# A change to a kernel

A Trainium2 kernel in raw Bass. Each change is traced through the code before it is run; then its result is given, and at the end why.

## The inputs

From the reference program:

~~~python
D_MODEL = 1024
BATCH = 1
SEQ = 256
DEPTH = 2
DEC_BATCH = 8
DEC_SEQ = 1
PAST_LEN = 2048
PAGE_SIZE = 128
D_CONV = D_MODEL // 2
CONV_W = 3
RET_HEADS = 4
RET_DK = 128
RET_DV = 128
D_RET = RET_HEADS * RET_DK
RET_CHUNK = 128
ROPE_BASE = 10000.0
D_FF = 3584
N_EXPERTS = 8
TOP_K = 2
D_EXPERT = 3584
D_PLE = 256
EPS = 1e-6
N_IN = 3 * D_CONV + 4 * D_RET + 2 * D_MODEL
N_DENSE = (DEPTH + 1) // 2
N_MOE = DEPTH // 2
kernel_name = "hybrid_conv_retention_moe_decoder_step"
_drawn_inputs = setup_inputs
def setup_inputs(seed: int = 0) -> dict:
    key = jax.random.key(seed)
    ks = jax.random.split(key, 32)
    f32 = jnp.float32
    nrm = lambda k, shape, scale: jax.random.normal(k, shape, f32) * scale
    gain = lambda k, shape: 1.0 + 0.02 * jax.random.normal(k, shape, f32)
    return {
        "x_prompt": nrm(ks[0], (BATCH, SEQ, D_MODEL), 1.0),
        "x_sample": nrm(ks[1], (DEC_BATCH, DEC_SEQ, D_MODEL), 1.0),
        "state_conv": nrm(ks[2], (DEPTH, DEC_BATCH, CONV_W - 1, D_CONV), 1.0),
        "state_ret": nrm(ks[3], (DEPTH, DEC_BATCH, RET_HEADS, RET_DK, RET_DV), 0.1),
        "p_prompt": nrm(ks[4], (DEPTH, BATCH, SEQ, D_PLE), 1.0),
        "p_sample": nrm(ks[5], (DEPTH, DEC_BATCH, DEC_SEQ, D_PLE), 1.0),
        "norm_mix_g": gain(ks[6], (DEPTH, D_MODEL)),
        "w_in": nrm(ks[7], (DEPTH, D_MODEL, N_IN), D_MODEL ** -0.5),
        "conv_w": nrm(ks[8], (DEPTH, CONV_W, D_CONV), CONV_W ** -0.5),
        "w_conv_out": nrm(ks[9], (DEPTH, D_CONV, D_MODEL), D_CONV ** -0.5),
        "w_ret_out": nrm(ks[10], (DEPTH, RET_HEADS * RET_DV, D_MODEL), (RET_HEADS * RET_DV) ** -0.5),
        "w_o": nrm(ks[11], (DEPTH, D_MODEL, D_MODEL), D_MODEL ** -0.5),
        "norm_ffn_g": gain(ks[12], (DEPTH, D_MODEL)),
        "w_dense_gu": nrm(ks[13], (N_DENSE, D_MODEL, 2 * D_FF), D_MODEL ** -0.5),
        "w_dense_down": nrm(ks[14], (N_DENSE, D_FF, D_MODEL), D_FF ** -0.5),
        "w_router": nrm(ks[15], (N_MOE, D_MODEL, N_EXPERTS), D_MODEL ** -0.5),
        "w_exp_gu": nrm(ks[16], (N_MOE, N_EXPERTS, D_MODEL, 2 * D_EXPERT), D_MODEL ** -0.5),
        "w_exp_down": nrm(ks[17], (N_MOE, N_EXPERTS, D_EXPERT, D_MODEL), D_EXPERT ** -0.5),
        "norm_ple_g": gain(ks[18], (DEPTH, D_MODEL)),
        "w_ple": nrm(ks[19], (DEPTH, D_PLE, D_MODEL), D_PLE ** -0.5),
        "w_ple_gate": nrm(ks[20], (DEPTH, D_MODEL, D_MODEL), D_MODEL ** -0.5),
        "norm_final_g": gain(ks[21], (D_MODEL,)),
    }
def setup_inputs(seed=0):
    import zlib
    import numpy as np
    out = dict(_drawn_inputs(seed))
    spreads = {}
    factors = {'norm_ple_g': 5.186, 'norm_final_g': 2.73}
    for name, (base, spread) in spreads.items():
        noise = np.random.default_rng([zlib.crc32(name.encode()), seed]).standard_normal(out[name].shape)
        drawn = base * np.exp(spread * noise) if base else spread * noise
        out[name] = __import__('jax').numpy.asarray(drawn.astype(out[name].dtype))
    for name, factor in factors.items():
        out[name] = (out[name] * factor).astype(out[name].dtype)
    return out
~~~

## The kernel

This version passes the check below. Parts that the changes do not touch are left out, as marked.

~~~python
import numpy as np
import concourse.bass as bass
from concourse import mybir
from contextlib import ExitStack
D = 1024
SEQ = 256
NB = 8
T = SEQ + NB
KT = D // 128
DC = 512
NH = 4
DK = 128
DR = NH * DK
# ... lines 14 to 17 left out
EPS = 1e-6
PAST = 2048
TT = 88
CH = 2048
RAW, CAST = 6, 3
AHEAD = 2
RING = 3
LINE = 0
C_ID, C_ONE, C_CENT = 0, 128, 256
C_COS, C_SIN = 384, 384 + T
C_DEC = C_SIN + T
C_KD = C_DEC + NH * SEQ
C_EYE24 = C_KD + NH * 2
# ... lines 31 to 37 left out
GAMMA = [1.0 - 2.0 ** (-5.0 - h) for h in range(NH)]
def constants():
# ... lines 40 to 42 left out
    c[:, C_CENT:C_CENT + 128] = np.eye(128) - 1.0 / DK
    half = DK // 2
    inv = (10000.0 ** (-np.arange(half) / half)).astype(np.float32)
    pos = np.concatenate([np.arange(SEQ), np.full(NB, PAST)]).astype(np.float32)
# ... lines 47 to 52 left out
    l = np.arange(SEQ)[None, :]
    s = DK ** -0.5
    for h in range(NH):
        lg = float(np.log(np.float32(GAMMA[h])))
        d = np.where(l >= m, np.exp(np.maximum(l - m, 0) * lg), 0.0) * s
        c[:, C_DEC + h * SEQ:C_DEC + (h + 1) * SEQ] = d
        for i in range(2):
            c[:, C_KD + 2 * h + i] = np.exp((SEQ - 1 - 128 * i - m[:, 0]) * lg) * s
# ... lines 61 to 99 left out
GAIN = {0: 0, 3: 8, 1: 16, 4: 24, 2: 32, 5: 40, 6: 48}
CONVW = 56
def program(nc, A, O):
# ... lines 103 to 106 left out
    with es:
        def sb(name, shape, dt=F32):
            return es.enter_context(nc.sbuf_tensor(name, shape, dt))
        def sem(name):
            return es.enter_context(nc.semaphore(name))
# ... lines 112 to 127 left out
        ub = sb("ub", [128, 4, 2 + SEQ])
        us = sb("us", [128, 4, NB])
# ... lines 130 to 137 left out
        scr = nc.alloc_sbuf_tensor_at("scr", [128, 20 * T], F32, offset=fr_at + 8 * T * 4)
# ... lines 139 to 143 left out
        PS = es.enter_context(nc.psum_tensor("PS", [128, 8, 512], F32))
        ident = con[:, C_ID:C_ID + 128]
        ones = con[:, C_ONE:C_ONE + 128]
        centre = con[:, C_CENT:C_CENT + 128]
        cos = con[:, C_COS:C_COS + T]
        sin = con[:, C_SIN:C_SIN + T]
        dec = con[:, C_DEC:C_DEC + NH * SEQ].rearrange("p (h l) -> p h l", h=NH)
# ... lines 151 to 165 left out
        def pg_tile(l, j):
            return pgt[:, j, :] if l == 0 else zt[:, 8 + j, :]
        xtok = z[:, 0:3 * D].rearrange("p (t f) -> p t f", t=3)
        praw = scr[:, 0:4 * T].rearrange("p (k t) -> p k t", k=4)
        CBt, CCt, CHt = zt[:, 0:4, :], zt[:, 4:8, :], zt[:, 8:12, :]
        Qt, Kt, Vt, Gt = zt[:, 12:16, :], zt[:, 16:20, :], zt[:, 20:24, :], zt[:, 24:28, :]
        rtmp = scr[:, 0:4 * T].rearrange("p (h t) -> p h t", h=4)
        ktok, vtok = scr[:, 0:256], scr[:, 256:512]
        sc = scr[:, 512:896]
        vd = fr[0:24, 8 * T + 896:8 * T + 1920].rearrange("p (b e) -> p b e", b=8)
        kraw = scr[0:24, 896:1024]
        kst = fr[0:24, 8 * T + 1920:8 * T + 2048]
        kst128 = fr[:, 8 * T + 1920:8 * T + 2048]
        vd128 = fr[:, 8 * T + 896:8 * T + 1920].rearrange("p (b e) -> p b e", b=8)
# ... lines 180 to 186 stand in the diff
        PG_BANK = (0, 1, 2, 4, 5, 6, 1, 2)
        PW1 = TB[1]["pw"]
        PW_BANK = ((PW1 - 3) % RING, (PW1 - 2) % RING)
        TOKL_BANK = (5, 6, (PW1 - 1) % RING)
        TOKENS = [(t, h) for h in range(2) for t in range(3)]
        def pw_bank(p):
            return PW_BANK[(p - PW1) % 2] if PW1 <= p < PW1 + 8 else p % RING
# ... lines 194 to 200 stand in the diff
        actT_h, actT_l = fr[:, act_at:act_at + 512], fr[:, act_at + 512:act_at + 1024]
        z_skip = (LINE - z_at) % 512 // 4
        gx = z[:, 3072 + z_skip:3072 + z_skip + D]
        hsum = scr[0:TT, 960:960 + 3 * D].rearrange("p (t f) -> p t f", t=3)
        NROW = 3 * TT + 128
        hrow = nc.dram_tensor("normed_rows", (3 * TT, D), F32, kind="Internal").ap()
        yrow = nc.dram_tensor("expert_rows", (NROW, D), F32, kind="Internal").ap()
        ys = z[:, 4096 + z_skip:4096 + z_skip + D]
        gh, gl = xh[:, 64:64 + D], xl[:, 0:D]
        yh, yl = xh[:, 64 + D:64 + 2 * D], xl[:, D:2 * D]
        sel = ph[0:TT, 0:2, :].rearrange("p a t -> p (a t)")[:, 0:384].rearrange("p (i s) -> p i s", i=3)
        selT = pl[:, 0, :]
        sgm, aam = z[:, z_skip:z_skip + 512], z[:, z_skip + 512:z_skip + 1024]
        rt = z[0:TT, 1600:2200]
# ... lines 215 to 233 left out
        pool_chain, dve_chain = sem("pool_chain"), sem("dve_chain")
        sq_ready, stat_ready, root_ready, rstd_ready = (sem("sq_ready"), sem("stat_ready"),
                                                        sem("root_ready"), sem("rstd_ready"))
        u_ready, y_conv, a32, a_hi, a_lo = (sem("u_ready"), sem("y_conv"), sem("a32"), sem("a_hi"),
                                            sem("a_lo"))
        cbt_ready, cout_sent = sem("cbt_ready"), sem("cout_sent")
        rope_ready, bank3_ready, vT_ready, ktok_ready, vtok_ready = (
            sem("rope_ready"), sem("bank3_ready"), sem("vT_ready"), sem("ktok_ready"), sem("vtok_ready"))
        score_ready, sc_ready, so_ready, so_sent = (
            sem("score_ready"), sem("sc_ready"), sem("so_ready"), sem("so_sent"))
        kv_outer, s_new = sem("kv_outer"), sem("s_new")
        s_in = [sem("s_in0"), sem("s_in1")]
        s_sent = [sem("s_sent0"), sem("s_sent1")]
# ... lines 247 to 254 stand in the diff
        psig = sem("psig")
        wr_hi, wr_lo = sem("wr_hi"), sem("wr_lo")
        tokh_ready, tokl_ready, tokh_done, tokl_done = (sem("tokh_ready"), sem("tokl_ready"),
                                                        sem("tokh_done"), sem("tokl_done"))
        logit_ready, route_act, route_dve, rank_ready, routed = (
            sem("logit_ready"), sem("route_act"), sem("route_dve"), sem("rank_ready"), sem("routed"))
        sel_ready, gath_ready, gx_left, gx_right = (sem("sel_ready"), sem("gath_ready"), sem("gx_left"),
                                                    sem("gx_right"))
        gT_ready, gh_done, gl_done = sem("gT_ready"), sem("gh_done"), sem("gl_done")
        zero_done, yrow_out, sidx_done, ys_done, ys_sent = (sem("zero_done"), sem("yrow_out"), sem("sidx_done"),
                                                                   sem("ys_done"), sem("ys_sent"))
        gone_done, row_done = sem("gone_done"), sem("row_done")
        acc_in, accT_ready, acc_added = sem("acc_in"), sem("accT_ready"), sem("acc_added")
# ... lines 268 to 283 left out
        epsb = sb("epsb", [128, 1])
# ... lines 285 to 291 left out
        scrt = scr[:, :].rearrange("p (t c) -> p t c", c=T)
# ... lines 293 to 447 left out
        def _(pool):
            n_chain = [0]
            def link(ins):
                n_chain[0] += 1
                ins.then_inc(pool_chain, 1)
                pool.wait_ge(pool_chain, n_chain[0])
            def squares(norm):
                tiles = KT
                for j in range(tiles):
                    pool.wait_ge(*x_at(norm, j))
                    if j == 0:
                        pool.wait_ge(stat_ready, turn_of(norm))
                        link(pool.tensor_tensor(sacc[:, :], x[:, 0, :], x[:, 0, :], ALU.mult))
                    else:
                        link(pool.tensor_tensor(sq[:, :], x[:, j, :], x[:, j, :], ALU.mult))
# ... lines 463 to 466 left out
                        else:
                            link(ins)
            def sums(norm):
                tiles = {0: 4, 6: 6}.get(norm, KT)
                for j in range(1, tiles):
# ... lines 472 to 479 left out
                    else:
                        link(ins)
# ... lines 482 to 485 left out
            for l in range(DEPTH):
# ... lines 487 to 502 left out
                pool.tensor_tensor(ub[:, :, 2:2 + SEQ], CCt[:, :, 0:SEQ], CHt[:, :, 0:SEQ], ALU.mult).then_inc(u_ready, 1)
                pool.tensor_tensor(us[:, :, :], CCt[:, :, SEQ:T], CHt[:, :, SEQ:T], ALU.mult).then_inc(u_ready, 1)
# ... lines 505 to 509 left out
                pool.tensor_copy(cbt[:, :, 0:2], ub[:, :, SEQ:SEQ + 2]).then_inc(pad_done, 1)
# ... lines 511 to 518 left out
                pool.tensor_copy(sq[:, 96:192].rearrange("p (h c b) -> p h c b", h=NH, c=3),
                                 Vt[:, :, SEQ:T].unsqueeze(2).to_broadcast([128, NH, 3, NB])).then_inc(kv_rows, 1)
# ... lines 521 to 523 left out
                for h in range(NH):
# ... lines 525 to 527 left out
                    if h + 2 < NH:
# ... lines 529 to 531 left out
                pool.wait_ge(oc_ready, l + 1)
                pool.tensor_tensor(rtmp, Qt, Qt, ALU.mult).then_inc(osq_ready, 1)
                pool.wait_ge(gsilu_ready, l + 1)
                pool.tensor_tensor(Qt, Qt, Gt, ALU.mult).then_inc(og_ready, 1)
# ... lines 536 to 545 left out
            for c in range(4):
                pool.dma_start(yrow.rearrange("(p a) f -> p a f", p=98)[:, :, 256 * c:256 * c + 256],
                               sq[0:98, 0:256].unsqueeze(1).to_broadcast([98, 4, 256])).then_inc(yrow_out, 16)
# ... lines 549 to 586 left out
        def dense_act(act, cast, root, split_x):
# ... lines 588 to 594 left out
            def hi(q, pos, turns=0):
                act.wait_ge(f_act, 1 + q + 3 * turns)
                dst = frt[:, ds(turns * 6 + 2 * pos, 2), :]
                nc.scalar.activation(dst, ffn_tiles(q)[2], ACT.Copy).then_inc(f_hi, 1)
# ... lines 599 to 619 left out
        def ple_act(act, cast, root, split_x, square, l, turns=0):
# ... lines 621 to 626 left out
            def final_tile(j):
                act.wait_ge(*x_at(6, j))
                nc.scalar.activation(xg_tile(j), x[:, j, :], ACT.Copy,
                                     scale=vec[:, GAIN[6] + j:GAIN[6] + j + 1]).then_inc(xg_done, 1)
# ... lines 631 to 664 left out
        def moe_act(act, cast, root, split_x, square, take_pw):
            b = CB[1]["ffn"]
            def token(n):
                tile, h = TOKENS[n]
                act.wait_ge(tokh_ready, n + 1)
                nc.scalar.activation(htok_h[:, tile, 512 * h:512 * h + 512],
                                     PS[0:TT, 3 + n % 2, :], ACT.Copy).then_inc(tokh_done, 1)
# ... lines 672 to 680 left out
            nc.scalar.activation(rt[:, 0:3], PS[0:TT, 7, 24:27], ACT.Abs_reciprocal_sqrt, bias=epsb[0:TT, :],
                                 scale=1.0 / D).then_inc(route_act, 1)
# ... lines 683 to 686 left out
            nc.scalar.activation(htok_l[:, tile, 512 * h:512 * h + 512],
                                 PS[0:TT, TOKL_BANK[2], :], ACT.Copy).then_inc(tokx_done, 1)
# ... lines 689 to 694 left out
            def gathered():
                act.wait_ge(gath_ready, 1)
                nc.scalar.activation(gx[:, 0:512], PS[:, 5, :], ACT.Copy).then_inc(gx_left, 1)
            def turned(it):
                for i in range(2):
                    act.wait_ge(gT_ready, it * 2 + i + 1)
                    nc.scalar.activation(gh[:, 512 * i:512 * i + 512], PS[:, 5 + i, :], ACT.Copy).then_inc(gh_done, 1)
            def gate(m):
                act.wait_ge(g_ready, m + 1)
                nc.scalar.activation(sgm, PS[:, 2, :], ACT.Silu, scale=srs[:, 0:1]).then_inc(sg_done, 1)
            def hi(m):
                act.wait_ge(aT_ready, m + 1)
                nc.scalar.activation(actT_h, PS[:, 4, :], ACT.Copy).then_inc(aTh_done, 1)
            def hi_half(m, i):
                act.wait_ge(aT_ready, m + 1)
                cols = slice(256 * i, 256 * i + 256)
                nc.scalar.activation(actT_h[:, cols], PS[:, 4, cols], ACT.Copy).then_inc(aTh_done, 1)
            def row_outputs(it):
                act.wait_ge(y_ready, it + 1)
                after(act, ys_sent, it * 16)
                for i in range(2):
                    nc.scalar.activation(ys[:, 512 * i:512 * i + 512], PS[:, i, :], ACT.Copy,
                                         scale=sgate[:, 0:1]).then_inc(ys_done, 1)
# ... lines 718 to 747 left out
            nc.scalar.activation(rt[0:1, 232:233], epsb[0:1, :], ACT.Silu)
# ... lines 749 to 766 left out
            for i in range(2):
                act.wait_ge(*((y_ready, last + 1) if i else (y_left, 1)))
                nc.scalar.activation(yh[:, 512 * i:512 * i + 512], PS[:, i, :], ACT.Copy,
                                     scale=sgate[:, 0:1]).then_inc(yh_done, 1)
# ... lines 771 to 778 left out
        def slot_chunk(b, s):
            return (b["conv"] if s < 2 else b["gate"] - 2) + s
# ... lines 781 to 783 left out
        def _(act):
            def cast(c, turns=0):
                act.wait_ge(raw_landed[c % RAW], 16 * (c // RAW + 1) + 16 * turns)
                if not (isinstance(turns, int) and c + RAW * turns < CAST):
                    act.wait_ge(chunk_begun, RAW * turns + c - CAST + 2)
                nc.scalar.activation(whi[:, c % CAST, :], raw[:, c % RAW, :], ACT.Copy).then_inc(hi_done, 1)
            def split_x(norm, tiles=range(KT)):
                for j in tiles:
                    act.wait_ge(*x_at(norm, j))
                    nc.scalar.activation((ph2t if norm == 2 else xht)[:, j, :], x[:, j, :], ACT.Copy,
                                         scale=vec[:, GAIN[norm] + j:GAIN[norm] + j + 1]).then_inc(xh_ready, 1)
# ... lines 795 to 797 left out
            def root(norm):
# ... lines 799 to 802 left out
                nc.scalar.activation(sq_root[:, :], PS[:, 3, 0:T], ACT.Abs_reciprocal_sqrt, bias=epsb[:, :],
                                     scale=1.0 / D).then_inc(root_ready, 1)
            act.dma_start(small[:, :], A["small_tiles"]).then_inc(in_small, 16)
            act.wait_ge(eps_done, 1)
            nc.scalar.activation(sgate[:, :], epsb[:, :], ACT.Copy).then_inc(xh_ready, 1)
# ... lines 808 to 810 left out
            for c, landed in enumerate((raw_half, raw_half2)):
                act.wait_ge(landed, 16)
                nc.scalar.activation(whi[:, c, 0:1024], raw[:, c, 0:1024], ACT.Copy).then_inc(half_hi, 1)
            split_x(0, range(4, 8))
            for c in range(2):
                act.wait_ge(raw_landed[c], 16)
                nc.scalar.activation(whi[:, c, 1024:CH], raw[:, c, 1024:CH], ACT.Copy).then_inc(hi_done, 1)
# ... lines 818 to 820 left out
            nc.scalar.activation(idr[:, :], ident, ACT.Copy).then_inc(idr_done, 1)
            for l in range(DEPTH):
# ... lines 823 to 828 left out
                for i in range(1, 14):
                    if l > 0 or i > 1:
                        cast(b["in"] + i + AHEAD)
                    if l == 0 and i == 5:
                        act.wait_ge(in_p, 16)
                        nc.scalar.activation(ph[:, :, :], praw, ACT.Copy).then_inc(p_hi, 1)
                act.wait_ge(a32, l + 1)
                nc.scalar.activation(fr[:, 0:4 * T], CHt, ACT.Copy).then_inc(a_hi, 1)
                act.wait_ge(rope_ready, 2 * l + 2)
                nc.scalar.activation(sq[:, 0:96].rearrange("p (h c b) -> p h c b", h=NH, c=3),
                                     Kt[:, :, SEQ:T].unsqueeze(2).to_broadcast([128, NH, 3, NB]),
                                     ACT.Copy).then_inc(k_rows, 1)
# ... lines 841 to 847 left out
                for s in range(SLOTS):
                    if s < NH:
                        h = s
                        act.wait_ge(bank3_ready, 6 * l + s + 1)
                        for i in range(2):
                            nc.scalar.activation(ktok[:, 128 * i:128 * i + 128], PS[:, 3, 128 * i:128 * i + 128], ACT.Copy,
                                                 scale=kd[:, 2 * h + i:2 * h + i + 1]).then_inc(ktok_ready, 1)
                        if s == 0:
                            act.wait_ge(kv_zero, l + 1)
                        nc.scalar.activation(kst, PS[0:24, 3, 256:384], ACT.Copy, scale=m1).then_inc(ktok_ready, 1)
                        nc.scalar.activation(kraw, PS[0:24, 3, 256:384], ACT.Copy).then_inc(kraw_ready, 1)
                    if 2 <= s < NH + 2:
                        act.wait_ge(bank3_ready, 6 * l + s + 1)
                        nc.scalar.activation(Qt[:, s - 2, SEQ:T], PS[:, 3, 384:384 + NB], ACT.Copy).then_inc(os_taken, 1)
                    if 1 <= s < NH + 1:
                        act.wait_ge(o_ready, 4 * l + s)
                        nc.scalar.activation(so[:, s - 1, :], PS[:, 5, 384:512], ACT.Copy).then_inc(so_ready, 1)
# ... lines 865 to 874 stand in the diff
                        act.wait_ge(tile_taken, t["conv"])
                    if s < 2:
                        for j in range(4 * s, 4 * s + 4):
                            p = t["conv"] + j
                            act.wait_ge(tile_ready, p + 1)
                            nc.scalar.activation(zt[:, j, :], PS[:, p % RING, 0:T], ACT.Copy).then_inc(tile_taken, 1)
                    if s > 2:
                        sigmoids(s - 1)
                    if s == 4:
                        nc.scalar.activation(Gt, Gt, ACT.Silu).then_inc(gsilu_ready, 1)
                    if s == 8:
                        act.wait_ge(r32, l + 1)
                        nc.scalar.activation(fr[:, 0:4 * T], Qt, ACT.Copy).then_inc(r_hi, 1)
                sigmoids(9)
# ... lines 889 to 891 left out
                def m_round(j):
                    act.wait_ge(m32, 8 * l + j + 1)
                    nc.scalar.activation(frt[:, 8 + j, :], zt[:, j, :], ACT.Copy).then_inc(m_hi, 1)
                def take_pw(j):
                    p = t["pw"] + j
                    act.wait_ge(tile_ready, p + 1)
                    nc.scalar.activation(zt[:, 20 + j, :], PS[:, pw_bank(p), 0:T], ACT.Copy).then_inc(tile_taken, 1)
# ... lines 899 to 902 left out
                for i in range(4):
                    cast(b["o"] + i + AHEAD)
                    if l == 1 and i == 0:
                        act.wait_ge(vtok_ready, 16)
                        nc.scalar.activation(wrh[:, :], wrr[:, :], ACT.Copy).then_inc(wr_hi, 1)
# ... lines 908 to 922 left out
            nc.scalar.activation(frs[:, 0, :], PS[:, 1, 0:3], ACT.Abs_reciprocal_sqrt, bias=epsb[:, :],
                                 scale=1.0 / D).then_inc(root_ready, 1)
            act.wait_ge(frs_ready, 1)
            for i in range(3):
                act.wait_ge(finT_ready, 1)
                nc.scalar.activation(xtok[:, i, 0:512], PS[:, FIN_BANK[i][0], :], ACT.Copy,
                                     scale=frs[:, 1, i:i + 1]).then_inc(out_left, 1)
            act.wait_ge(out_left, 3)
            act.wait_ge(out_right, 3)
            act.dma_start(O["y_sample"][:, 0, :], xtok[128 - NB:128, 2, :]).then_inc(out_sent, 16)
# ... lines 933 to 976 left out
        def ple_dve(dve, v, cast, recip, take, split_x, l, turns=0):
# ... lines 978 to 1022 left out
        def moe_dve(dve, v, cast, recip, take, split_x, link, n_chain, newton):
# ... lines 1024 to 1055 left out
            link(v.tensor_copy(idf[:, :, :], idx[:, :, :]))
            for i in range(2):
                ins = v.tensor_tensor(eq[:, i], iota8.unsqueeze(1).to_broadcast([TT, 3, 8]),
                                      idf[:, :, i:i + 1].to_broadcast([TT, 3, 8]), ALU.is_equal)
# ... lines 1060 to 1067 left out
            link(v.tensor_scalar(posm[:, :, 0:NE], PS[0:TT, 7, 32:56].rearrange("p (t e) -> p t e", t=3),
                                 10000.0, None, ALU.add))
            link(v.tensor_tensor(posm[:, :, 0:NE], posm[:, :, 0:NE], mask, ALU.mult))
            link(v.tensor_scalar(posm[:, :, 0:NE], posm[:, :, 0:NE], -10000.0, None, ALU.add))
# ... lines 1072 to 1079 left out
            link(v.tensor_scalar(rt[:, 232:235], PS[0:TT, 7, 24:27], 1.0 / D, EPS, ALU.mult, ALU.add))
            newton(rg[:, :, 0], rt[:, 232:235], rt[:, 0:3])
            link(v.tensor_tensor(dif, top[:, :, 0:2], top[:, :, 0:1].to_broadcast([TT, 3, 2]), ALU.subtract))
            v.tensor_tensor(dif, dif, rg[:, :, 0:1].to_broadcast([TT, 3, 2]), ALU.mult).then_inc(route_dve, 1)
            link(v.max(cnt[:, 0:8], PS[0:1, 7, 64:72]))
            link(v.tensor_scalar(cnt[:, 8:9], cnt[:, 0:1], 128.5, 1.0, ALU.is_gt, ALU.add))
            link(v.scalar_tensor_tensor(cnt[:, 9:10], cnt[:, 0:1], 256.5, cnt[:, 8:9], ALU.is_gt, ALU.add))
# ... lines 1087 to 1098 left out
            link(v.tensor_tensor(den, ex[:, :, 0], ex[:, :, 1], ALU.add))
            link(v.reciprocal(rden, den))
            link(v.tensor_tensor(gt, ex, rden.unsqueeze(2).to_broadcast([TT, 3, 2]), ALU.mult))
            for i in range(2):
                v.tensor_tensor(gm[:, i], eq[:, i], gt[:, :, i:i + 1].to_broadcast([TT, 3, 8]), ALU.mult).then_inc(dve_chain, 1)
# ... lines 1104 to 1241 left out
        def _(dve):
            v = nc.vector
            n_chain = [0]
            def link(ins):
                n_chain[0] += 1
                ins.then_inc(dve_chain, 1)
                dve.wait_ge(dve_chain, n_chain[0])
            def cast(c, turns=0):
                dve.wait_ge(hi_done, RAW * turns + c + 1)
                v.tensor_tensor(wlo[:, c % CAST, :], raw[:, c % RAW, :],
                                whi[:, c % CAST, :].bitcast(F32), ALU.subtract).then_inc(lo_done, 1)
# ... lines 1253 to 1260 left out
            def newton(y, ms, y0, last=None):
                link(v.tensor_tensor(ms, ms, y0, ALU.mult))
                link(v.scalar_tensor_tensor(ms, ms, -0.5, y0, ALU.mult, ALU.mult))
                if last is None:
                    link(v.scalar_tensor_tensor(y, ms, 1.5, y0, ALU.add, ALU.mult))
                else:
                    v.scalar_tensor_tensor(y, ms, 1.5, y0, ALU.add, ALU.mult).then_inc(last, 1)
            def recip(norm):
                k = turn_of(norm)
                dve.wait_ge(root_ready, k + 1)
                v.tensor_scalar(nwt[:, :], PS[:, 3, 0:T], 1.0 / D, EPS, ALU.mult, ALU.add).then_inc(ms_ready, 1)
                dve.wait_ge(ms_ready, k + 1)
                newton(rstd[:, :], nwt[:, :], sq_root[:, :], rstd_ready)
# ... lines 1274 to 1278 left out
            v.memset(epsb[:, :], EPS).then_inc(eps_done, 1)
# ... lines 1280 to 1307 left out
            for l in range(DEPTH):
# ... lines 1309 to 1322 left out
                def rope(X, half, n):
                    def tab(a, lo):
                        return a[lo:lo + 64, :].unsqueeze(1).to_broadcast([64, 4, T])
                    if half == 0:
                        v.tensor_tensor(rtmp[0:64], X[64:128], tab(sin, 64), ALU.mult).then_inc(dve_chain, 1)
                        n_chain[0] += 1
                        link(v.tensor_tensor(rtmp[64:128], X[0:64], tab(sin, 0), ALU.mult))
                    else:
                        link(v.tensor_tensor(X, X, cos.unsqueeze(1).to_broadcast([128, 4, T]), ALU.mult))
                        v.tensor_tensor(X, X, rtmp, ALU.add).then_inc(rope_ready, 1)
                        dve.wait_ge(rope_ready, n)
                old = cst[:, l, :, :].rearrange("p k (b w) -> p k b w", w=2)
                def conv(tap):
                    for j in range(4):
                        w = vec[:, CONVW + 12 * l + 4 * tap + j:CONVW + 12 * l + 4 * tap + j + 1]
                        yp, ys = CCt[:, j, 0:SEQ], CCt[:, j, SEQ:T]
                        if tap == 2:
                            v.tensor_scalar(yp, ub[:, j, 2:2 + SEQ], w, None, ALU.mult).then_inc(dve_chain, 1)
                            ins = v.tensor_scalar(ys, us[:, j, :], w, None, ALU.mult)
                        else:
                            v.scalar_tensor_tensor(yp, ub[:, j, tap:tap + SEQ], w, yp, ALU.mult, ALU.add).then_inc(dve_chain, 1)
# ... lines 1344 to 1347 left out
                for i in range(13):
# ... lines 1349 to 1355 left out
                    elif i in (9, 10):
                        if l == 0 and i == 9:
                            dve.wait_ge(in_con, 16)
                        rope(Qt, i - 9, 2 * l + 1)
# ... lines 1360 to 1368 left out
                    for n in (2 * s - 4, 2 * s - 3):
                        dve.wait_ge(gsig, 16 * l + n + 1)
                        v.tensor_tensor(zt[:, n, :], zt[:, n, :], gate_tile(n), ALU.mult).then_inc(a_gated, 1)
                for s in range(SLOTS):
                    if 1 <= s < NH + 1:
                        r = 4 * l + s - 1
                        def state(hf):
                            dve.wait_ge(kv_outer, 2 * r + hf + 1)
                            S = St[r % 2][:, 512 * hf:512 * hf + 512]
                            v.scalar_tensor_tensor(S, S, float(np.float32(GAMMA[s - 1])), PS[:, 7, :],
                                                   ALU.mult, ALU.add).then_inc(s_new, 1)
                        dve.wait_ge(s_in[r % 2], 16 * (r // 2 + 1))
                        state(0)
                    if s < NH:
# ... lines 1383 to 1388 stand in the diff
                        dve.wait_ge(vst_ready, 8 * l + 2 * s + 1)
                        v.scalar_tensor_tensor(vst, PS[0:24, 6, 256:384], float(DK ** -0.5), vst.bitcast(F32),
                                               ALU.mult, ALU.subtract).then_inc(vst_ready, 1)
                        dve.wait_ge(vst_ready, 8 * l + 2 * s + 2)
# ... lines 1393 to 1413 stand in the diff
                    if s == 0:
                        dve.wait_ge(a32, l + 1)
                    if s == 9:
                        dve.wait_ge(r32, l + 1)
                        dve.wait_ge(r_hi, l + 1)
                        v.tensor_tensor(fr[:, 4 * T:8 * T].rearrange("p (k t) -> p k t", k=4), Qt,
                                        frt[:, 0:4, :].bitcast(F32), ALU.subtract).then_inc(r_lo, 1)
                    if s == 2:
                        dve.wait_ge(tile_taken, t["gate"])
                    if s >= 2:
                        for n in (2 * s - 4, 2 * s - 3):
                            take(t["gate"] + n, gate_tile(n), rstd[:, :])
                def m_rest(j):
                    dve.wait_ge(m_hi, 8 * l + j + 1)
                    v.tensor_tensor(frt[:, 16 + j, :], zt[:, j, :], frt[:, 8 + j, :].bitcast(F32),
# ... lines 1429 to 1465 left out
                else:
                    moe_dve(dve, v, cast, recip, take, split_x, link, n_chain, newton)
            dve.wait_ge(root_ready, 6)
            link(v.tensor_scalar(frs[:, 2, :], PS[:, 1, 0:3], 1.0 / D, EPS, ALU.mult, ALU.add))
            newton(frs[:, 1, :], frs[:, 2, :], frs[:, 0, :], frs_ready)
# ... lines 1471 to 1486 left out
        def moe_pe(pe, ready, three, tiles_hi, tile_lo, stat):
            mm = nc.tensor.matmul
# ... lines 1489 to 1500 left out
            def token(src, bank, n):
                tile, h = TOKENS[n]
                for k in range(4):
                    ins = mm(PS[0:TT, bank, 128 * k:128 * k + 128],
# ... lines 1505 to 1538 left out
            for i in range(3):
                ins = mm(PS[0:TT, 7, 24 + i:25 + i], sacc[:, TT * i:TT * i + TT], ones[:, 0:1], start=True, stop=True)
# ... lines 1541 to 1550 left out
            for i in range(3):
                for j in range(i + 1):
                    mm(PS[0:TT, 7, 32 + 8 * i:40 + 8 * i], tri if j == i else con[0:TT, C_ONE:C_ONE + TT],
                       mask[:, j, :], start=j == 0, stop=j == i)
            for j in range(3):
                ins = mm(PS[0:TT, 7, 64:72], con[0:TT, C_ONE:C_ONE + TT], mask[:, j, :], start=j == 0, stop=j == 2)
# ... lines 1557 to 1559 left out
            def gather():
                pe.wait_ge(sel_ready, 3)
                for h in range(2):
                    for n, tok in enumerate((htok_h, htok_l)):
                        for i in range(3):
                            ins = mm(PS[:, 5 + h, :], sel[:, i, :], tok[:, i, 512 * h:512 * h + 512],
                                     start=n == 0 and i == 0, stop=n == 1 and i == 2)
                    ins.then_inc(gath_ready, 1)
            def turn_operands(it):
                for h, done in enumerate((gx_left, gx_right)):
# ... lines 1570 to 1573 left out
                    for k in range(4):
                        ins = nc.tensor.transpose(PS[:, 5 + h, 128 * k:128 * k + 128],
                                                  gx[:, 512 * h + 128 * k:512 * h + 128 * k + 128], ident)
                    ins.then_inc(gT_ready, 1)
            def up(c, s, bank, turns, done=None):
                ready(c + s, turns)
                for k in range(4):
# ... lines 1581 to 1583 left out
                    ins = mm(PS[:, bank, :], gh[:, 128 * kk:128 * kk + 128], wh, start=kk == 0, stop=False)
                    if k == 0:
                        ins.then_inc(chunk_begun, 1)
                    mm(PS[:, bank, :], gh[:, 128 * kk:128 * kk + 128], wl, start=False, stop=False)
                    ins = mm(PS[:, bank, :], gl[:, 128 * kk:128 * kk + 128], wh, start=False, stop=kk == 7)
                if s == 1:
                    ins.then_inc(done, 1)
            def down_chunk(c, turns, s, first, last, halves=False):
# ... lines 1592 to 1595 left out
                for n, (k, h) in enumerate(order):
# ... lines 1597 to 1601 left out
                    ins = mm(PS[:, h, :], ah, wh, start=first and kk == 0, stop=False)
                    if n == 0:
                        ins.then_inc(chunk_begun, 1)
                    mm(PS[:, h, :], ah, wl, start=False, stop=False)
                    ins = mm(PS[:, h, :], al, wh, start=False, stop=last and kk == 3)
# ... lines 1607 to 1613 left out
            def turn(m):
                pe.wait_ge(aa_done, m + 1)
                for k in range(4):
                    ins = nc.tensor.transpose(PS[:, 4, 128 * k:128 * k + 128], aam[:, 128 * k:128 * k + 128], ident)
# ... lines 1618 to 1627 left out
            def scatter(tiles):
                for j in tiles:
# ... lines 1630 to 1632 left out
                    mm(out, yh[:, 128 * j:128 * j + 128], selT, start=True, stop=False)
                    mm(out, yl[:, 128 * j:128 * j + 128], selT, start=False, stop=True).then_inc(scat_ready, 1)
            def table(it):
                for i in range(3):
                    ins = mm(PS[:, 7, 0:2 + ITEMS], sel[:, i, :].bitcast(F32), rg[:, i, :], start=i == 0, stop=i == 2)
                ins.then_inc(table_ready, 1)
            def turn_sel(it):
                pe.wait_ge(slot_gate, it + 1)
                for i in range(3):
                    ins = mm(PS[:, 7, 128 + TT * i:128 + TT * i + TT], sel[:, i, :], idr[0:TT, 0:TT], start=True, stop=True)
# ... lines 1643 to 1759 left out
        def _(pe):
            mm = nc.tensor.matmul
# ... lines 1762 to 1770 left out
            def three(out, wh, wl, ah, al, first, last, begins=False):
                ins = mm(out, wh, ah, start=first, stop=False)
                if begins:
                    ins.then_inc(chunk_begun, 1)
                mm(out, wh, al, start=False, stop=False)
                return mm(out, wl, ah, start=False, stop=last)
# ... lines 1777 to 1830 left out
            def tiles_hi(c, p, ks, ns, begins=True):
                for k in ks:
                    for n in ns:
                        at = 256 * k + 128 * n
                        wh = whi[:, c % CAST, at:at + 128]
                        ins = mm(PS[:, in_bank(p + n), 0:T], wh, xht[:, k, :], start=k == 0, stop=False)
                        if begins and k == 0 and n == 0:
                            ins.then_inc(chunk_begun, 1)
                        mm(PS[:, in_bank(p + n), 0:T], wh, xlt[:, k, :], start=False, stop=False)
            def tile_lo(c, p, n, begins=False):
                for k in range(KT):
                    at = 256 * k + 128 * n
                    ins = mm(PS[:, in_bank(p + n), 0:T], wlo[:, c % CAST, at:at + 128], xht[:, k, :],
# ... lines 1844 to 1847 left out
            def first_in():
# ... lines 1849 to 1851 left out
                def high(c, hf):
                    for x_part, done in ((xht, xh_ready), (xlt, xl_ready)):
                        for k in range(4 * hf, 4 * hf + 4):
# ... lines 1855 to 1858 left out
                            for n in range(2):
                                at = 256 * k + 128 * n
                                ins = mm(PS[:, in_bank(p + 2 * c + n), 0:T], whi[:, c, at:at + 128], x_part[:, k, :],
# ... lines 1862 to 1864 left out
                def low(c, hf):
                    for n in range(2):
                        for k in range(4 * hf, 4 * hf + 4):
                            at = 256 * k + 128 * n
                            ins = mm(PS[:, in_bank(p + 2 * c + n), 0:T], wlo[:, c, at:at + 128], xht[:, k, :],
# ... lines 1870 to 1884 left out
                mm(PS[:, 3, 0:T], ones, sacc[:, :], start=True, stop=False)
                mm(PS[:, 3, 0:T], ones, nwt[:, :], start=False, stop=True).then_inc(stat_ready, 1)
# ... lines 1887 to 1900 left out
            def stat(norm):
# ... lines 1902 to 1904 left out
                mm(PS[:, 3, 0:T], ones, sacc[:, :], start=True, stop=True).then_inc(stat_ready, 1)
            pe.wait_ge(warm_ready, 1)
            for i in range(6):
                ins = mm(PS[:, 7, 0:T], sq[:, 0:128], sq[:, :], start=True, stop=True)
            ins.then_inc(tile_ready, 1)
            for l in range(DEPTH):
# ... lines 1911 to 1925 left out
                for s in range(SLOTS):
                    if s > 0 and s <= NH:
                        h, r = s - 1, 4 * l + s - 1
                        pe.wait_ge(ktok_ready, 3 * r + 3)
                        pe.wait_ge(kst_ready, r + 1)
                        pe.wait_ge(vtok_ready, 2 * r + 2)
                        if r > 0:
                            pe.wait_ge(s_new, 2 * r)
                            pe.wait_ge(o_taken, r)
                        def outer(hf):
                            mm(PS[:, 7, :].rearrange("p (b e) -> p b e", b=4), kst128, vd128[:, 4 * hf:4 * hf + 4, :],
                               start=True, stop=True).then_inc(kv_outer, 1)
                        outer(0)
                        for i in range(2):
# ... lines 1940 to 1947 stand in the diff
                    if s < NH + 2:
                        if s > 2:
                            pe.wait_ge(os_taken, 4 * l + s - 2)
                        if s < NH:
                            for i in range(2):
                                nc.tensor.transpose(PS[:, 3, 128 * i:128 * i + 128], Kt[:, s, 128 * i:128 * i + 128], ident)
                            ins = nc.tensor.transpose(PS[0:24, 3, 256:384], sq[:, 24 * s:24 * s + 24], ident)
                        if s >= 2:
                            r = 4 * l + s - 2
                            pe.wait_ge(s_new, 2 * r + 2)
                            for i in range(NB):
                                ins = mm(PS[:, 3, 384 + i:385 + i], St[r % 2][:, 128 * i:128 * i + 128],
                                         Qt[:, s - 2, SEQ + i:SEQ + i + 1], start=True, stop=True)
                        ins.then_inc(bank3_ready, 1)
                    if s < NH:
                        for i in range(2):
                            nc.tensor.transpose(PS[:, 6, 128 * i:128 * i + 128], Vt[:, s, 128 * i:128 * i + 128], ident)
                        nc.tensor.transpose(PS[0:24, 6, 256:384], sq[:, 96 + 24 * s:120 + 24 * s], ident).then_inc(vT_ready, 1)
                        mm(PS[:, 4, 0:256], Kt[:, s, 0:128], Qt[:, s, 0:256], start=True, stop=True)
                        mm(PS[:, 4, 256:384], Kt[:, s, 128:256], Qt[:, s, 128:256], start=True, stop=True).then_inc(score_ready, 1)
# ... lines 1968 to 1988 stand in the diff
                        chunk(b["conv"] + s, t["conv"] + 4 * s, 4, 4, frt[:, 0:4, :], frt[:, 4:8, :])
                    else:
                        chunk(b["gate"] + s - 2, t["gate"] + 2 * s - 4, 8, 2, xht, xlt)
                pe.wait_ge(r_lo, l + 1)
                for i in range(2):
                    chunk(b["ret"] + i, t["ret"] + 4 * i, 4, 4, frt[:, 0:4, :], frt[:, 4:8, :])
                chunk_late(b["o"], t["o"], (m_lo, [8 * l + k + 1 for k in range(8)]), None, frt[:, 8:16, :], frt[:, 16:24, :])
                for i in range(1, 4):
                    chunk(b["o"] + i, t["o"] + 2 * i, 8, 2, frt[:, 8:16, :], frt[:, 16:24, :])
                if l == 0:
                    for hf in range(2):
                        c0, t0 = b["ffn"] + 22 * hf, t[f"gu{hf}"]
                        if hf == 0:
                            chunk(c0, t0, 8, 2, xht, xlt, each=x_split(8), norm=1, at_tile=1, at_k=2)
# ... lines 2003 to 2016 left out
            def final(k):
# ... lines 2018 to 2020 left out
                for i, at in enumerate(FIN_AT):
                    ins = nc.tensor.transpose(PS[:, FIN_BANK[i][k // 4], 128 * (k % 4):128 * (k % 4) + 128],
                                              xg_tile(k)[:, at:at + 128], ident)
# ... lines 2024 to 2030 left out
            for i, at in enumerate(FIN_AT):
                for n, part in enumerate((nwt, sq_tile(6, 7))):
                    ins = mm(PS[:, 1, i:i + 1], part[:, at:at + 128], ones[:, 0:1], start=n == 0, stop=n == 1)
# ... lines 2034 to 2036 left out
_OUTS = [("y_prompt", (1, SEQ, D)), ("y_sample", (NB, 1, D)), ("conv_tiles", (DEPTH, 128, 4, 18)),
         ("ret_tiles", (DEPTH, 128, NH, DK)), ("state_tiles", (DEPTH, NH, 128, NB * DK))]
def tiles_of(rows):
    return np.ascontiguousarray(np.swapaxes(rows, -1, -2).reshape(*rows.shape[:-2], -1, 128, rows.shape[-2]))
def laid_out(inputs):
# ... lines 2042 to 2048 left out
    convs = tiles_of(np.asarray(inputs["state_conv"]).reshape(DEPTH, 2 * NB, DC)).transpose(2, 0, 1, 3).reshape(128, -1)
# ... lines 2050 to 2052 left out
    given["state_tiles"] = np.ascontiguousarray(state.reshape(DEPTH, NH, DK, NB * DK))
    given["constants"] = constants()
    return given
def kernel(**inputs):
# ... lines 2057 to 2070 left out
    conv_sample = conv[..., 2:].reshape(DEPTH, 128, 4, NB, 2).transpose(0, 3, 4, 2, 1).reshape(DEPTH, NB, CW - 1, DC)
    ret_prompt = out["ret_tiles"].reshape(DEPTH, DK, NH, DK).transpose(0, 2, 1, 3).reshape(DEPTH, 1, NH, DK, DK)
    ret_sample = out["state_tiles"].reshape(DEPTH, NH, DK, NB, DK).transpose(0, 3, 1, 2, 4)
    return tuple(np.ascontiguousarray(a) for a in (out["y_prompt"], out["y_sample"], conv_prompt, ret_prompt,
                                                   conv_sample, ret_sample))
~~~

## The check

Each version is built for the chip and then run in the instruction-level simulator with its race detector on. The run must end, and the outputs must be finite and agree with the reference within bounds. A version can fail by a data race, a semaphore race, a deadlock, NaN or inf, wrong values, a read of memory that it has not written, or a refusal by the build. The simulator fills memory that was never written with NaN and refuses most reads of bytes that still belong to an earlier tile. The race detector takes semaphore waits and drains, with what follows from them, as order. Queue order serves between TensorE's matmuls and transposes, except in the row-tile case below; on another engine it does not order a compute instruction's write after an earlier compute instruction's read, whatever the distance. It also counts as data races, when nothing orders them, two engines on one PSUM bank and 32-partition quadrant, reads included; two matmuls from different row tiles of one tiling mode into one bank and quadrant; and two Pool instructions in which different Q7 cores both read or both write the same 16 partitions, the cores being counted from each operand's start partition. A wait on an engine's compute instruction covers its earlier compute instructions. Most reads of SBUF or PSUM bytes last written under another tensor's name are refused, padding included.

## Change 1, to the kernel above

~~~diff
--- before.py
+++ after.py
@@ -180,7 +180,9 @@
         kv128 = fr[:, 8 * T + 896:8 * T + 2048]
         St = [scr[:, 2112 + 1024 * i:3136 + 1024 * i] for i in range(2)]
         so = scr[:, 4160:4672].rearrange("p (h e) -> p h e", h=4)
-        diag = scr[0:TT, 1056:2112].rearrange("p (n c) -> p n c", c=TT)
+        rinv = scr[:, 4 * T:8 * T].rearrange("p (h t) -> p h t", h=4)
+        vcen = scr[:, 4672:4928].rearrange("p (i e) -> p i e", i=2)
+        vsum = scr[:, 4928:4930]
         FIN_AT = (0, 128, T - 128)
         FIN_BANK = ((3, 4), (5, 6), (7, 0))
         LAST_BANK = (5, 6, 2, 3, 4, 5, 6, 2)
@@ -194,7 +196,6 @@
         def bank_of(p):
             j = p - TB[1]["pg"]
             return PG_BANK[j] if 0 <= j < 8 else p % RING
-        gstat = scr[0:TT, 5184:5208].rearrange("p (a n) -> p a n", a=2)
         htok_h = fr[0:TT, 0:3072].rearrange("p (t f) -> p t f", t=3)
         htok_l = fr[0:TT, 3072:6144].rearrange("p (t f) -> p t f", t=3)
         act_at = 6144 + (LINE - (fr_at + 4 * 6144)) % 512 // 4
@@ -247,8 +248,8 @@
         o_ready, o_taken, os_taken, cent_ready, oc_ready, osq_ready, og_ready = (
             sem("o_ready"), sem("o_taken"), sem("os_taken"), sem("cent_ready"), sem("oc_ready"),
             sem("osq_ready"), sem("og_ready"))
-        var_ready, groot_ready, diag_ready, rsb_ready = (
-            sem("var_ready"), sem("groot_ready"), sem("diag_ready"), sem("rsb_ready"))
+        vsum_ready, vcen_ready = sem("vsum_ready"), sem("vcen_ready")
+        var_ready, groot_ready = sem("var_ready"), sem("groot_ready")
         gsilu_ready, r32, r_hi, r_lo = sem("gsilu_ready"), sem("r32"), sem("r_hi"), sem("r_lo")
         gsig, a_gated, m32, m_hi, m_lo = sem("gsig"), sem("a_gated"), sem("m32"), sem("m_hi"), sem("m_lo")
         f_silu, f_act, f_hi, f_lo = sem("f_silu"), sem("f_act"), sem("f_hi"), sem("f_lo")
@@ -865,10 +866,11 @@
                         nc.scalar.activation(Qt[:, s - 1, 0:SEQ], PS[:, 5, 0:SEQ], ACT.Copy).then_inc(o_taken, 1)
                     if s == 6:
                         act.wait_ge(cent_ready, l + 1)
-                        nc.scalar.activation(Qt, PS[:, 4:8, 0:T], ACT.Copy).then_inc(oc_ready, 1)
+                        nc.scalar.activation(Qt[:, :, SEQ:T], PS[:, 4, 0:NH * NB].rearrange("p (h b) -> p h b", h=NH),
+                                             ACT.Copy).then_inc(oc_ready, 1)
                     if s == 7:
                         act.wait_ge(var_ready, l + 1)
-                        nc.scalar.activation(gstat[:, 1, :], PS[0:TT, 3, 0:12], ACT.Abs_reciprocal_sqrt, bias=epsb[0:TT, :],
+                        nc.scalar.activation(rinv, PS[:, 4:8, 0:T], ACT.Abs_reciprocal_sqrt, bias=epsb[:, :],
                                              scale=1.0 / DK).then_inc(groot_ready, 1)
                     cast(slot_chunk(b, s) + AHEAD)
                     if s == 0:
@@ -1383,6 +1385,9 @@
                         dve.wait_ge(vT_ready, 4 * l + s + 1)
                         v.tensor_copy(vtok, PS[:, 6, 0:256]).then_inc(vtok_ready, 1)
                         v.tensor_scalar(vst, PS[0:24, 6, 256:384], m2, None, ALU.mult).then_inc(vst_ready, 1)
+                        dve.wait_ge(vtok_ready, 8 * l + 2 * s + 1)
+                        v.tensor_reduce(vsum, vtok.rearrange("p (i e) -> p i e", i=2), mybir.AxisListType.X,
+                                        ALU.add).then_inc(vsum_ready, 1)
                         dve.wait_ge(ktok_ready, 12 * l + 3 * s + 3)
                         dve.wait_ge(kraw_ready, 4 * l + s + 1)
                         v.tensor_tensor(kst, kraw, kst.bitcast(F32), ALU.subtract).then_inc(kst_ready, 1)
@@ -1393,21 +1398,23 @@
                         dve.wait_ge(kst_ready, 4 * l + s + 1)
                         v.tensor_tensor(vd, vst.bitcast(F32).unsqueeze(1).to_broadcast([24, 8, 128]),
                                         eye24.unsqueeze(2).to_broadcast([24, 8, 128]), ALU.mult).then_inc(vtok_ready, 1)
+                        dve.wait_ge(vsum_ready, 4 * l + s + 1)
+                        v.scalar_tensor_tensor(vcen, vsum.unsqueeze(2).to_broadcast([128, 2, 128]), -1.0 / DK,
+                                               vtok.rearrange("p (i e) -> p i e", i=2), ALU.mult,
+                                               ALU.add).then_inc(vcen_ready, 1)
                         dve.wait_ge(score_ready, 4 * l + s + 1)
                         v.tensor_tensor(sc[:, 0:256], PS[:, 4, 0:256], dec[:, s, :], ALU.mult).then_inc(sc_ready, 1)
                         v.tensor_tensor(sc[:, 256:384], PS[:, 4, 256:384], dec[:, s, 0:128], ALU.mult).then_inc(sc_ready, 1)
                     if 1 <= s < NH + 1:
                         state(1)
                     if s == 7:
+                        dve.wait_ge(var_ready, l + 1)
+                        link(v.tensor_scalar(rtmp, PS[:, 4:8, 0:T], 1.0 / DK, EPS, ALU.mult, ALU.add))
                         dve.wait_ge(groot_ready, l + 1)
-                        link(v.tensor_scalar(gstat[:, 0, :], PS[0:TT, 3, 0:12], 1.0 / DK, EPS, ALU.mult, ALU.add))
-                        newton(gstat[:, 1, :], gstat[:, 0, :], gstat[:, 1, :])
-                        v.tensor_tensor(diag, ident[0:TT, 0:TT].unsqueeze(1).to_broadcast([TT, 12, TT]),
-                                        gstat[:, 1, :].unsqueeze(2).to_broadcast([TT, 12, TT]), ALU.mult).then_inc(diag_ready, 1)
+                        newton(rinv, rtmp, rinv)
                     if s == 8:
-                        dve.wait_ge(rsb_ready, l + 1)
                         dve.wait_ge(og_ready, l + 1)
-                        v.tensor_tensor(Qt, Qt, PS[:, 4:8, 0:T], ALU.mult).then_inc(r32, 1)
+                        v.tensor_tensor(Qt, Qt, rinv, ALU.mult).then_inc(r32, 1)
                     cast(slot_chunk(b, s) + AHEAD)
                     if 3 <= s < 7:
                         gated(s - 1)
@@ -1940,8 +1947,9 @@
                             mm(PS[:, 5, 384:512], ktok[:, 128 * i:128 * i + 128], vtok[:, 128 * i:128 * i + 128],
                                start=i == 0, stop=i == 1)
                         pe.wait_ge(sc_ready, 2 * r + 2)
-                        mm(PS[:, 5, 0:256], vtok[:, 0:128], sc[:, 0:256], start=True, stop=False, skip_group_check=True)
-                        mm(PS[:, 5, 128:256], vtok[:, 128:256], sc[:, 256:384], start=False, stop=True,
+                        pe.wait_ge(vcen_ready, r + 1)
+                        mm(PS[:, 5, 0:256], vcen[:, 0, :], sc[:, 0:256], start=True, stop=False, skip_group_check=True)
+                        mm(PS[:, 5, 128:256], vcen[:, 1, :], sc[:, 256:384], start=False, stop=True,
                            skip_group_check=True).then_inc(o_ready, 1)
                         pe.wait_ge(s_new, 2 * r + 1)
                         outer(1)
@@ -1968,21 +1976,13 @@
                     if s == 6:
                         pe.wait_ge(os_taken, 4 * l + 4)
                         pe.wait_ge(o_taken, 4 * l + 4)
-                        for h in range(NH):
-                            ins = mm(PS[:, 4 + h, 0:T], centre, Qt[:, h, :], start=True, stop=True)
-                        ins.then_inc(cent_ready, 1)
+                        mm(PS[:, 4, 0:NH * NB].rearrange("p (h b) -> p h b", h=NH), centre, Qt[:, :, SEQ:T],
+                           start=True, stop=True).then_inc(cent_ready, 1)
                     if s == 7:
                         pe.wait_ge(osq_ready, l + 1)
                         for h in range(NH):
-                            for i in range(3):
-                                ins = mm(PS[0:TT, 3, 3 * h + i:3 * h + i + 1], rtmp[:, h, TT * i:TT * i + TT],
-                                         ones[:, 0:1], start=True, stop=True)
+                            ins = mm(PS[:, 4 + h, 0:T], ones, rtmp[:, h, :], start=True, stop=True)
                         ins.then_inc(var_ready, 1)
-                    if s == 8:
-                        pe.wait_ge(diag_ready, l + 1)
-                        for h in range(NH):
-                            ins = mm(PS[:, 4 + h, 0:T], ones[0:TT, :], diag[:, 3 * h:3 * h + 3, :], start=True, stop=True)
-                        ins.then_inc(rsb_ready, 1)
                     if s < 2:
                         if s == 0:
                             pe.wait_ge(a_lo, l + 1)
~~~

### Trace

1. Hunks in order.
 - Views: `diag` and `gstat` go. `rinv` = scr 1056:2112 on 128 partitions, `vcen` = scr 4672:4928, `vsum` = scr 4928:4930.
 - Semaphores: `diag_ready` and `rsb_ready` go; `vsum_ready` and `vcen_ready` come.
 - ACT s=6 copies only bank 4, columns 0:32, to the sample columns of Qt. ACT s=7 reads banks 4..7 into `rinv`.
 - DVE s<4 gains a reduce to `vsum` and a centring to `vcen`. DVE s=7 reads banks 4..7 into `rtmp` and runs Newton into `rinv`. DVE s=8 multiplies Qt by `rinv`.
 - PE uses `vcen` in the bank 5 output, centres only sample columns into bank 4 (s=6), sums squares with `ones` into banks 4..7 (s=7), and loses its s=8 block.

2. Space and overlap. scr has 20*264 = 5280 columns and `vsum` ends at 4930, so the views fit. `so` ends at 4672, where `vcen` begins, and `St[1]` ends at 4160. Whether a left-out view such as `gate_tile` lies in 4672:4930 is not printed, so nothing is claimed there.

3. `rinv` shares bytes with `vd128` (scr 896:1920 under the name fr) and `kst128` (1920:2048). Could ACT overwrite them too early? Their last PE reader is outer(1) at s=4. It precedes the s=7 matmul that raises `var_ready`, matmuls complete in program order, and ACT waits for `var_ready` l+1. In layer 1 the fr names are read again; `act.wait_ge(kv_zero, l + 1)` shows a fresh zeroing per layer, though the pool line itself is left out. The old `diag` lay on the same columns, but only on 88 partitions. `kv128` by name is all 128 partitions.

4. `vsum` and `vcen`, l=0, s=0. `vtok` raises `vtok_ready` to 1, and the new wait is 8*0+0+1 = 1. The `vd` write brings it to 2. For s=3 the wait is 7, after six earlier increments and the copy. For l=1, s=0 it is 9. The reduce waits for the copy, then the centring waits for `vsum_ready` 4l+s+1. Both inputs are SBUF, both start at partition 0, and the output is SBUF. The operation is (vsum * -1/128) + vtok, which is v minus its mean over e. `vtok` is token by e, so the mean is over the right axis.

5. Could `vsum` or `vcen` at s=1 overwrite data still in use? The s=0 `vsum` reader is the s=0 centring. Later DVE work at s=1 begins with `state(0)`, waiting for `kv_outer` 1. That PE matmul follows only `vtok_ready`, so it does not by itself cover the centring. However, the s=1 copy waits for `vT_ready`. Does PE reach it after the centring? PE at s=1 waits `vcen_ready` 1, runs the output matmuls, then at s<NH issues the transpose that raises `vT_ready` to 2. DVE waits `vT_ready` 4l+s+1 = 2 before the copy. That covers the PE reading of `vcen` and the DVE reading of `vsum`. Middle and last trips have the same shape.

6. PE output: [e, l] = `vcen`.T @ `sc`, with columns 0:256 start=True and 128:256 accumulated. The state matmul in bank 5, columns 384:512, is complete before it. The result is the centred output for the prompt columns, since centring over e is linear.

7. s=6. PE waits `os_taken` and `o_taken` 4l+4, so all of Qt is in place. Output is 4*8 = 32 fp32 columns in bank 4, whose last reader, DVE's `sc`, is covered by `sc_ready` 2r+2. ACT reads it into Qt SEQ:T. The pool waits `oc_ready`, whose ACT increment also covers the earlier prompt copies into Qt.

8. s=7, PE. It waits `osq_ready`. Bank 4's ACT reader precedes `oc_ready`, hence `osq_ready`. Bank 5 is covered by `o_taken`, bank 6 by `vtok_ready` 2r+2, and bank 7 by `s_new` 8l+8 taken at s=5. Each matmul writes 264 columns, within a bank, and the contraction over 128 partitions with `ones` gives the broadcast sum of squares.

9. s=7, the two readers. ACT has `act.wait_ge(var_ready, l + 1)` and then `activation(rinv, PS[:, 4:8, 0:T], ...)`. DVE has `dve.wait_ge(var_ready, l + 1)` and then `tensor_scalar(rtmp, PS[:, 4:8, 0:T], ...)`. With l=0 both wait for value 1, raised once by the last sum matmul. Does something order the two reads? `dve.wait_ge(groot_ready, l + 1)` now stands after the PSUM read and its link, so it orders only Newton. The removed code waited for `groot_ready` before reading bank 3, and `recip` waits `root_ready` before its own read of bank 3. In the other direction, ACT waits before its own read for nothing DVE raises after DVE's read: the link goes to `dve_chain`, on which only DVE waits here. DVE's `cast` wait on `hi_done` is after the read as well.

10. So ScalarE and VectorE read banks 4..7 on all four quadrants with no order. The Trainium skill's PSUM page says that any two engines on one bank and quadrant at once collide, reads against reads included, and colliding reads mostly return wrong data. The check counts this pair as a race, reads included. Both are released by the same increment, so they would also overlap in time.

11. Remaining places. DVE's write of `rtmp` follows `var_ready`, so PE has finished reading it. Newton reads `rinv` after `groot_ready` and uses it as y0 and y: the last operation rewrites each element in place. At s=8, after `og_ready`, does the read of `rinv` wait for Newton's last link? `newton(..., last=None)` ends with a link, so yes. No wait on `diag_ready` or `rsb_ready` remains in printed code. Later PE writes to banks 4..7 come after the `r_lo` wait, which follows `r32`, and DVE's `groot_ready` wait covers ACT's read too.

12. Weighing: the arithmetic and the semaphore counts hold. The one certain fault is the unordered pair of PSUM reads at s=7 in layer 0, present on every schedule. The forecast is a data race, as a PSUM bank conflict between ACT and DVE.

Verdict before the run: it fails with a data race (chance of passing: 4 in 100).

### Result

The version failed with a data race.

~~~text
PsumBankConflict: PSUM bank conflict (core 0): Activation READ(PS) and the earlier DVE READ(PS) both use PSUM bank 4, partitions 0-31, and nothing orders them: the earlier instruction is DVE instruction #169 and engine Activation is only synchronized with DVE instructions through #163.
Prior Instruction I-3292 : DVE TensorScalarPtr wait:S[var_ready]>=1 out=[dt.float32@scr_50_set:[[5280, 128], [1, 1056]]] in=[dt.float32@PS_set+2048:[[4096, 128], [512, 4], [1, 264]], 0.0078125, 0.000001] op0=AluOpType.mult reverse0=False op1=AluOpType.add reverse1=False apply_transpose=False is_tensor_scalar_addr=False is_scalar_tensor_tensor=False is_tensor_tensor_scan=False negate_second_output=False  update:S[dve_chain]++1
Current Instruction I-1553 : ACT Activation wait:S[var_ready]>=1 out=[dt.float32@scr_50_set+1056:[[5280, 128], [1, 1056]]] in=[dt.float32@PS_set+2048:[[4096, 128], [512, 4], [1, 264]], dt.float32@epsb_set:[[1, 128], [1, 1]], 0.0078125, 0] func=ActivationFunctionType.Abs_reciprocal_sqrt  update:S[groot_ready]++1
~~~

## Trying a fix

Step 9 of the trace found this fault. Instruction I-1553 is the Activation read into `rinv`, and I-3292 (#169) is the DVE read into `rtmp`. Both wait only for `var_ready` >= 1 and meet in bank 4, partitions 0-31; Activation's knowledge of DVE ends at #163.

~~~diff
--- before.py
+++ after.py
@@ -1410,6 +1410,6 @@
                     if s == 7:
                         dve.wait_ge(var_ready, l + 1)
+                        dve.wait_ge(groot_ready, l + 1)
                         link(v.tensor_scalar(rtmp, PS[:, 4:8, 0:T], 1.0 / DK, EPS, ALU.mult, ALU.add))
-                        dve.wait_ge(groot_ready, l + 1)
                         newton(rinv, rtmp, rinv)
                     if s == 8:
~~~

`groot_ready` rises when ACT has finished reading banks 4..7, so the moved wait orders the DVE read after it and still covers Newton's reads of `rinv`. No count or address changes, and before it raises `groot_ready` ACT waits for nothing that DVE raises later in s=7, so no cycle appears. What remains is a second fault hidden in left-out lines, such as a later use of the columns of `rinv` or `vcen`; a pass is likely. Chance of passing: 84 in 100.

The patched version passed the check.

The run confirms that the order through `groot_ready` closes the race, and no second fault showed in the simulator; the patched version was not run on a chip. The patch cures the fault: DVE's read of the banks now follows ACT's completed read. It gives up the overlap of those two reads and nothing of the change. The `var_ready` wait left on DVE is implied by the one on `groot_ready`. The printed code shows no other place to mend.

## Why change 1 failed

The deciding rule is that two engines may not be unordered on one PSUM bank and quadrant, reads included. It is stated by the check and by the Trainium skill's PSUM page. Before the change, DVE's wait on `groot_ready` stood ahead of its read of bank 3.

A chip would likely be harmed: that page measured ScalarE-read with VectorE-read on one bank and quadrant raising `PSUM_COLLISION`, with wrong data mostly returned. On this kernel that is not run.

The trace in hindsight. The forecast was right, and by the true cause. Steps 9 and 10 decided it, and both hold. Step 3 leaned on the left-out line behind `kv_zero`, and step 2 left open whether an unseen view lies in 4672:4930; the failure does not settle these, but the patched version keeps the same views and passes, which settles them for the simulator. Step 5 says that the matmul behind `kv_outer` 1 follows only `vtok_ready`; that is inexact, since PE also waits for `ktok_ready` and `kst_ready` before `outer(0)`. None of the three covers the centring, so the step's conclusion stands.

To carry over. When two engines access the same PSUM bank and 32-partition quadrant, check that semaphore waits, direct or through other engines, put one access after the other has completed, even where both only read. One semaphore value that releases both does not order them; accesses to different banks or quadrants need no such order.
